# A change to a kernel

A Trainium2 kernel in raw Bass. Each change is traced through the code before it is run; then its result is given, and at the end why.

## The inputs

From the reference program:

~~~python
D_MODEL = 1024
BATCH = 1
SEQ = 512
DEPTH = 2
GRID_W = 64
CTX_LEN = 256
N_MOD = 6
LN_EPS = 1e-6
DEEPNORM_ALPHA = (2 * DEPTH) ** 0.25
DEEPNORM_BETA = (8 * DEPTH) ** -0.25
MLA_HEADS = 8
MLA_Q_RANK = 384
MLA_KV_RANK = 256
MLA_NOPE = 64
MLA_ROPE = 32
MLA_V = 64
MLA_SCALE = (MLA_NOPE + MLA_ROPE) ** -0.5
ROPE_BASE = 10000.0
ATTN_BLOCK = 128
GLA_HEADS = 4
GLA_DK = 64
GLA_DV = 128
GLA_GATE_RANK = 16
GLA_TAU = 16.0
GLA_CHUNK = 64
EV_WIDTHS = (MLA_Q_RANK, MLA_KV_RANK, MLA_ROPE,
             GLA_HEADS * GLA_DK, GLA_HEADS * GLA_DK, GLA_HEADS * GLA_DV, GLA_HEADS * GLA_DV,
             GLA_GATE_RANK, GLA_GATE_RANK)
EV_SPLITS = tuple(sum(EV_WIDTHS[:i + 1]) for i in range(len(EV_WIDTHS) - 1))
EV_IN = sum(EV_WIDTHS)
MIX_OUT = MLA_HEADS * MLA_V + GLA_HEADS * GLA_DV
RG_WIDTH = 1280
RG_BLOCKS = 10
RG_BW = RG_WIDTH // RG_BLOCKS
RG_CONV = 4
RG_CONV_LEFT = 2
RG_C = 8.0
PEER_HEADS = 8
PEER_NK = 128
PEER_N = PEER_NK * PEER_NK
PEER_TOPK = 16
~~~

The reference program's inputs, by name, type and shape:

~~~text
x: float32 [1, 512, 1024]
c: float32 [1, 1024]
ctx: float32 [1, 256, 1024]
c_ctx: float32 [1024]
mod_w: float32 [2, 1024, 6144]
mod_b: float32 [2, 6144]
ln_g: float32 [2, 2, 1024]
ln_b: float32 [2, 2, 1024]
ev_w_in: float32 [1, 1024, 2240]
ev_q_norm: float32 [1, 384]
ev_kv_norm: float32 [1, 256]
ev_w_uq: float32 [1, 384, 768]
ev_w_ukv: float32 [1, 256, 1024]
ev_gla_wa2: float32 [1, 2, 16, 256]
ev_gla_ba: float32 [1, 2, 256]
ev_gla_norm: float32 [1, 512]
ev_w_out: float32 [1, 1024, 1024]
od_w_in: float32 [1, 1024, 2560]
od_conv_w: float32 [1, 4, 1280]
od_conv_b: float32 [1, 1280]
od_gate_w: float32 [1, 2, 2, 10, 128, 128]
od_gate_b: float32 [1, 2, 2, 1280]
od_lambda: float32 [1, 2, 1280]
od_w_out: float32 [1, 1280, 1024]
peer_wq: float32 [2, 1024, 2048]
peer_k1: float32 [2, 128, 128]
peer_k2: float32 [2, 128, 128]
peer_u: float32 [2, 16384, 1024]
peer_v: float32 [2, 16384, 1024]
~~~

## The kernel

This version passes the check below. Parts that the changes do not touch are left out, as marked.

~~~python
from contextlib import ExitStack, contextmanager
from itertools import count
import itertools
import numpy as np
import concourse.bass as bass
from concourse import mybir
F32 = mybir.dt.float32
F16 = mybir.dt.float16
I32 = mybir.dt.int32
U32 = mybir.dt.uint32
ALU = mybir.AluOpType
ACT = mybir.ActivationFunctionType
AX = mybir.AxisListType
P = 128
D = 1024
KD = D // P
SEQ, CTX = 512, 256
TOK = CTX + SEQ
TILES = TOK // P
# ... lines 20 to 25 left out
HEADS, Q_RANK, KV_RANK, NOPE, ROPE, V_DIM = 8, 384, 256, 64, 32, 64
# ... lines 27 to 38 left out
def signals(nc, *names):
# ... lines 40 to 43 left out
    sems = [nc.alloc_semaphore(f"{n}_{stage}") for n in names]
# ... lines 45 to 65 left out
def modulation_vectors(nc, io, mods, ones, cond, H, ident):
    with ExitStack() as c:
        sb = lambda n, s: c.enter_context(nc.sbuf_tensor(n, s, F32))
# ... lines 69 to 71 left out
        with signals(nc, "cond_in", "bias_in", "silu_done", "prod", "added", "stored", "rows_in",
                     *[f"w_in{j}" for j in range(FIRST)]) as sems:
            cond_in, bias_in, silu_done, prod, added, stored, rows_in = sems[:7]
# ... lines 75 to 113 left out
def modulate_columns(nc, mods, H, hh, hl, ident, layer, shift, first_tile, tag):
    o_sh, o_sc = (layer * N_MOD + shift) * D, (layer * N_MOD + shift + 1) * D
    tiles = list(range(first_tile, TILES))
    with ExitStack() as c:
# ... lines 118 to 120 left out
        with signals(nc, "vec_in", "scaled", "modulated", "turned", "high_done", "low_done") as (
                vec_in, scaled, modulated, turned, high_done, low_done):
            with nc.Block() as block:
# ... lines 124 to 157 left out
                def _(act):
                    for i, t in enumerate(tiles):
                        act.wait_ge(turned, i + 1)
                        nc.scalar.activation(hh[:, :, i * P:i * P + P], pt[i % 2][:, :, :], ACT.Copy).then_inc(high_done, 1)
def three_products(high, low, by_high, by_low):
    return (high, by_high), (high, by_low), (low, by_high)
class TableSplit:
# ... lines 165 to 173 left out
    def store(self, sp, i):
# ... lines 175 to 185 left out
    def high(self, act, i):
# ... lines 187 to 190 left out
        self.nc.scalar.activation(self.cut[b][:, 0, :], self.raw[r], ACT.Copy).then_inc(self.high_made, 1)
# ... lines 192 to 210 left out
def project_l0(nc, io, hh, hl, PT, V, parts):
    with ExitStack() as c:
        sb = lambda n, s, d=F32: c.enter_context(nc.sbuf_tensor(n, s, d))
# ... lines 214 to 220 left out
        ps = [c.enter_context(nc.psum_tensor(f"pps{j}", [P, 1024], F32)) for j in range(2)]
        pv = [c.enter_context(nc.psum_tensor(f"ppv{j}", [P, 512], F32)) for j in range(2)]
        with signals(nc, "wv_in", "wv_high", "wv_cut", "v_prod", "v_copied", "w_in0", "w_in1", "w_cut", "prod", "copied",
# ... lines 224 to 228 left out
            with nc.Block() as block:
# ... lines 230 to 245 left out
                def _(pool):
# ... lines 247 to 251 left out
                    with pool.Fori(1, N_PROJ // 2) as it:
                        step.base, step.n = it * 2 - 1, 0
                        for j in range(2):
                            pool.wait_ge(w_in[j], it * 16 + 16)
                            pool.wait_ge(prod, it * 2 + (j + 1))
# ... lines 257 to 259 left out
                def _(pe):
                    pe.sem_inc(prod, 2)
                    with pe.Fori(0, N_PROJ // 2) as it:
                        for j in range(2):
# ... lines 264 to 270 left out
                            last.then_inc(prod, 1)
# ... lines 272 to 281 left out
                def _(act):
                    act.sem_inc(copied, 2)
                    for j in range(2):
                        act.wait_ge(w_in[j], 16)
                        nc.scalar.activation(wh[j][:, :, :], w[j][:, :, :], ACT.Copy).then_inc(w_high, 1)
                    act.dma_start(wv[:, :, :], io["ev_w_v"]).then_inc(wv_in, 16)
                    for x, group in enumerate(groups):
                        if 1 <= x <= N_PROJ:
                            act.wait_ge(prod, x + 2)
                            nc.scalar.activation(PT[:, x - 1, :], ps[(x - 1) % 2][:, 0:TOK], ACT.Copy).then_inc(copied, 1)
# ... lines 292 to 311 left out
def latent_norms(nc, io, PT, ones, ident):
    with ExitStack() as c:
        sb = lambda n, s: c.enter_context(nc.sbuf_tensor(n, s, F32))
# ... lines 315 to 324 left out
        with signals(nc, "ln_in", "squared", "summed", "rooted", "placed", "spread", "own", "eps_set") as (
                ln_in, squared, summed, rooted, placed, spread, own, eps_set):
            with nc.Block() as block:
# ... lines 328 to 332 left out
                def _(pe):
                    for j, (k0, k1) in enumerate(groups):
                        pe.wait_ge(squared, j + 1)
# ... lines 336 to 346 left out
                def _(act):
                    act.wait_ge(eps_set, 1)
                    for j, rank in enumerate((Q_RANK, KV_RANK)):
                        act.wait_ge(summed, j + 1)
                        nc.scalar.activation(roots[:, j * TILES:j * TILES + TILES], sums[j][:, :], ACT.Sqrt, scale=1.0 / rank,
                                             bias=eps[:, :]).then_inc(rooted, 1)
                @block.vector
                def _(dve):
                    step = InOrder(dve, own)
                    nc.vector.memset(eps[:, :], EPS).then_inc(eps_set, 1)
                    for k0, k1 in groups:
                        nc.vector.tensor_tensor(sq[:, k0:k1, :], PT[:, k0:k1, :], PT[:, k0:k1, :], ALU.mult).then_inc(squared, 1)
# ... lines 359 to 375 left out
def attention(nc, io, PT, MIX, ident, halves, HS, parts):
    PAIRS = HEADS // 2
    STEPS = HEADS * TILES
    W_Q, W_K = 3 * P, 2 * NOPE
    with ExitStack() as c:
        sb = lambda n, s: c.enter_context(nc.sbuf_tensor(n, s, F32))
# ... lines 382 to 394 left out
        ps = lambda n, s: c.enter_context(nc.psum_tensor(n, s, F32))
        A = [ps(f"at_A{j}", [P, 1024]) for j in range(2)]
        T = ps("at_T", [P, 1024])
# ... lines 398 to 404 left out
        with signals(nc, *names) as (cs_in, wv_in, w_in0, w_in1, q_done, k_done, v_done, q_copied, k_copied, v_copied, roped, score, maxed,
# ... lines 406 to 414 left out
            with nc.Block() as block:
# ... lines 416 to 433 left out
                def _(pe):
# ... lines 435 to 461 left out
                    def scores(n):
                        h, i = place(n)
                        if n >= 2:
                            pe.wait_ge(exped, n - 1)
# ... lines 466 to 469 left out
                    def turn(n):
# ... lines 471 to 475 left out
                        last.then_inc(turned, 1)
# ... lines 477 to 509 left out
                def _(act):
                    for g in range(PAIRS):
                        for s in range(2):
                            h = 2 * g + s
                            act.wait_ge(q_done, h + 1)
                            nc.scalar.activation(q[0:64, h, :], A[s][0:64, 0:TOK], ACT.Copy).then_inc(q_copied, 1)
                        act.wait_ge(k_done, g + 1)
                        for s in range(2):
                            nc.scalar.activation(k[2 * g + s][0:64, :], T[64 * s:64 * s + 64, 0:TOK], ACT.Copy).then_inc(k_copied, 1)
                        for t in range(2 * g, min(2 * g + 2, TILES)):
                            act.wait_ge(v_done, t + 1)
                            nc.scalar.activation(v[:, :, t, :], C[t % 2][:, :].rearrange("p (h d) -> p h d", d=V_DIM), ACT.Copy).then_inc(v_copied, 1)
                    act.wait_ge(roped, HEADS)
                    for n in range(STEPS + 1):
                        if n < STEPS:
                            act.wait_ge(maxed, n + 1)
                            if n >= 2:
                                act.wait_ge(turned, n - 1)
                            nc.scalar.activation(prob[n % 2][:, 0:keys(n)], A[n % 2][:, 0:keys(n)], ACT.Exp, scale=MLA_SCALE,
                                                 bias=small[:, n % 2, 1:2], accum_out=small[:, n % 2, 2:3]).then_inc(exped, 1)
                        if n >= 1:
                            o = n - 1
                            act.wait_ge(turned, o + 1)
                            if o >= 4:
                                act.wait_ge(av_done, o // 2 - 1)
                            nc.scalar.activation(probT[o % 4][:, 0:keys(o)], T[:, 0:keys(o)], ACT.Copy).then_inc(pt_copied, 1)
# ... lines 536 to 538 left out
                def _(dve):
# ... lines 540 to 549 left out
                    for n in range(STEPS + 3):
                        if 1 <= n <= STEPS:
                            e = n - 1
                            dve.wait_ge(exped, e + 1)
# ... lines 554 to 574 left out
def gla_decays(nc, io, mods, cond, HS, halves, PT, p, g):
    LIM = 80.0 * TAU
    with ExitStack() as c:
        sb = lambda n, s: c.enter_context(nc.sbuf_tensor(f"{n}{p}", s, F32))
# ... lines 579 to 598 left out
        with signals(nc, "loaded", "reset_set", "z_prod", "z_read", "logs", "mid_diff", "cum_done", "total_diff", "exp_done",
# ... lines 600 to 603 left out
            with nc.Block() as block:
# ... lines 605 to 641 left out
                def _(act):
                    step = InOrder(act, aown)
                    for d in range(2):
                        act.wait_ge(z_prod, d + 1)
                        nc.scalar.activation(z[:, d, :], Z[d][:, 0:TOK], ACT.Identity, bias=ba[:, p, d:d + 1]).then_inc(z_read, 1)
# ... lines 647 to 649 left out
                    nc.scalar.activation(az[:, :, :], az[:, :, :], ACT.Ln, bias=1.0).then_inc(logs, 1)
                    act.wait_ge(mid_diff, 1)
                    nc.scalar.activation(ex[:, :, :], z[:, :, :], ACT.Exp, scale=1.0 / TAU).then_inc(exp_done, 1)
                    act.wait_ge(ex_used, 2)
                    nc.scalar.activation(ex[:, :, :], z[:, :, :], ACT.Exp, scale=-1.0 / TAU).then_inc(exp_done, 1)
                    act.wait_ge(ex_used, 3)
                    nc.scalar.activation(ex[:, :, :], cum[:, :, :], ACT.Exp, scale=1.0 / TAU).then_inc(exp_done, 1)
                    act.wait_ge(ex_used, 5)
                    act.wait_ge(total_diff, 1)
                    nc.scalar.activation(ex[:, :, :], az[:, :, :], ACT.Exp, scale=1.0 / TAU).then_inc(exp_done, 1)
# ... lines 660 to 700 left out
def gla_states(nc, V, ident, p, g):
    with ExitStack() as c:
        kwr = c.enter_context(nc.sbuf_tensor(f"g_kwr{p}", [P, 2, TILES, P], F32))
        T = c.enter_context(nc.psum_tensor(f"g_T{p}", [P, 2, 4, P], F32))
        U = [c.enter_context(nc.psum_tensor(f"g_U{j}{p}", [P, 4, GDV], F32)) for j in range(4)]
        slot = lambda ch: U[2 * (ch % 2) + (ch // 2) // 4][:, (ch // 2) % 4, :]
        kw, S, dec = g["kw"], g["S"], g["dec"]
        with signals(nc, "turned", "copied", "update_done", "state_done", "own") as (turned, copied, update_done, state_done, own):
            with nc.Block() as block:
                @block.tensor
                def _(pe):
                    for d in range(2):
# ... lines 713 to 716 left out
                        last.then_inc(turned, 1)
# ... lines 718 to 729 left out
                def _(act):
                    for d in range(2):
                        act.wait_ge(turned, d + 1)
                        nc.scalar.activation(kwr[:, d, 0:4, :], T[:, 0, :, :], ACT.Copy).then_inc(copied, 1)
                        nc.scalar.activation(kwr[:, d, 4:6, :], T[:, 1, 0:2, :], ACT.Copy).then_inc(copied, 1)
# ... lines 735 to 746 left out
def gla_outputs(nc, io, V, MIX, keep, p, g, parts):
    with ExitStack() as c:
        SC = [[c.enter_context(nc.psum_tensor(f"g_SC{b}{d}{p}", [P, P], F32)) for d in range(2)] for b in range(2)]
        O = [c.enter_context(nc.psum_tensor(f"g_O{b}{p}", [P, P], F32)) for b in range(2)]
        qe, ke, qs, S, sc = g["qe"], g["ke"], g["qs"], g["S"], g["sc"]
        count = len(SPLIT_OUTPUTS)
        with signals(nc, "score", "kept", "out_done", "out_copied") as (score, kept, out_done, out_copied), \
                table_split(nc, io, parts, SPLIT_FIRST[2 + p], f"go{p}") as rows:
            with nc.Block() as block:
# ... lines 756 to 799 left out
                def _(act):
                    for n in range(2 * TILES):
                        h, t = divmod(n, TILES)
                        act.wait_ge(out_done, n + 1)
                        nc.scalar.activation(MIX[:, 4 + 2 * p + h, t * P:t * P + P], O[n % 2][:, :], ACT.Copy).then_inc(out_copied, 1)
                        if n in SPLIT_OUTPUTS:
                            rows.high(act, SPLIT_OUTPUTS.index(n))
def gla_norm_gate(nc, io, mods, PT, MIX, ones, ident, early):
    with ExitStack() as c:
        sb = lambda n, s: c.enter_context(nc.sbuf_tensor(n, s, F32))
# ... lines 810 to 815 left out
        with signals(nc, "loaded", "eps_set", "squared", "summed", "rooted", "gated", "weighed", "placed", "spread", "own") as (
                loaded, eps_set, squared, summed, rooted, gated, weighed, placed, spread, own):
            with nc.Block() as block:
# ... lines 819 to 825 left out
                def _(pe):
                    for h in range(GH):
                        pe.wait_ge(squared, h + 1)
# ... lines 829 to 837 left out
                def _(act):
                    for h in range(GH):
                        nc.scalar.activation(sq[:, h, :], MIX[:, 4 + h, :], ACT.Square).then_inc(squared, 1)
# ... lines 841 to 843 left out
                    nc.scalar.activation(roots[:, :], sums, ACT.Sqrt, scale=1.0 / GDV, bias=eps[:, :]).then_inc(rooted, 1)
# ... lines 845 to 865 left out
        sb = lambda n, s, d=F32: c.enter_context(nc.sbuf_tensor(n, s, d))
# ... lines 867 to 872 left out
             "S": sb("g_S", [P, 2, CHUNKS, GDV]),
# ... lines 874 to 905 left out
def project_and_norm(nc, io, mods, H, src, w_name, tiles, layer, which, tag, after=None, out=None, later=None, early={}, parts=None):
# ... lines 907 to 912 left out
    with ExitStack() as c:
        sb = lambda n, s: c.enter_context(nc.sbuf_tensor(f"{tag}_{n}", s, F32))
# ... lines 915 to 924 left out
        ps = [c.enter_context(nc.psum_tensor(f"{tag}_ps{j}", [P, D], F32)) for j in range(2)]
# ... lines 926 to 934 left out
        with signals(nc, "mvec_in", "shifting", "modulated", "turned", "high_done", "low_done", "vec_in", "prod", "read", "var_done", "rooted", "eps_set", "normed", "own", "stored",
# ... lines 936 to 941 left out
            with nc.Block() as block:
# ... lines 943 to 972 left out
                def _(pe):
                    def product(i):
                        if i >= 2:
                            pe.wait_ge(read, i - 1)
# ... lines 977 to 982 left out
                        last.then_inc(prod, 1)
                    def turn(i):
# ... lines 985 to 989 left out
                        last.then_inc(turned, 1)
# ... lines 991 to 1010 left out
                def _(act):
                    def high(i):
                        act.wait_ge(turned, i + 1)
                        nc.scalar.activation(hh[:, :, i * P:i * P + P], pt[i % 2][:, :, :], ACT.Copy).then_inc(high_done, 1)
                    act.wait_ge(eps_set, 1)
                    for i in range(n + 3):
                        if i < n:
                            act.wait_ge(var_done, i + 1)
                            nc.scalar.activation(mv[:, i % YB, 2:3], mv[:, i % YB, 1:2], ACT.Sqrt, bias=eps[:, :]).then_inc(rooted, 1)
# ... lines 1020 to 1024 left out
                def _(dve):
# ... lines 1026 to 1028 left out
                    def gather(i):
# ... lines 1030 to 1032 left out
                        if w_name:
                            dve.wait_ge(prod, i + 1)
# ... lines 1035 to 1037 left out
                        nc.vector.tensor_tensor(yi[:, :], f, vec[1 if t < CTX_TILES else 0][:, :], ALU.mult).then_inc(read, 1)
                        dve.wait_ge(read, i + 1)
# ... lines 1040 to 1044 left out
                    def scale(i):
# ... lines 1046 to 1051 left out
                    def modulate(i):
# ... lines 1053 to 1057 left out
                        if i >= 2:
                            dve.wait_ge(turned, i - 1)
# ... lines 1060 to 1072 left out
                    for i in range(n + 3):
                        if i < n:
                            gather(i)
                        if 1 <= i <= n:
                            scale(i - 1)
# ... lines 1078 to 1100 left out
def table_ring(nc, layer):
    with ExitStack() as c:
        ring = lambda n, d: [c.enter_context(nc.sbuf_tensor(f"ca_{n}{b}{layer}", [P, KD, P], d)) for b in range(RING)]
        ur, uh, ul = ring("ur", F32), ring("uh", F16), ring("ul", F16)
# ... lines 1105 to 1109 left out
def split_ring(nc, layer):
    with ExitStack() as c:
        us = [c.enter_context(nc.sbuf_tensor(f"ca_us{b}{layer}", [P, 2, KD, P], F16)) for b in range(SPLIT_RING)]
        yield SplitRing(us, c.enter_context(signals(nc, *[f"u_in{b}" for b in range(SPLIT_RING)])))
def peer_scores(nc, io, hh, hl, scores, layer, first_tile, ring, parts):
# ... lines 1115 to 1118 left out
    with ExitStack() as c:
        w = [c.enter_context(nc.sbuf_tensor(f"sc_w{j}{layer}", [P, KD, P], F32)) for j in range(2)]
        wh = [c.enter_context(nc.sbuf_tensor(f"sc_wh{j}{layer}", [P, KD, P], F16)) for j in range(2)]
        wl = [c.enter_context(nc.sbuf_tensor(f"sc_wl{j}{layer}", [P, KD, P], F16)) for j in range(2)]
# ... lines 1123 to 1127 left out
        S = [c.enter_context(nc.psum_tensor(f"sc_S{j}{layer}", [P, 8, P], F32)) for j in range(2)]
        with signals(nc, "keys_in", "w_in0", "w_in1", "q_prod", "q_copied", "s_prod", "s_copied", "stored0", "stored1",
                     "w_cut", "pown", "w_high") as (keys_in, w_in0, w_in1, q_prod, q_copied, s_prod, s_copied, stored0, stored1, w_cut, pown, w_high):
# ... lines 1131 to 1135 left out
            with nc.Block() as block:
# ... lines 1137 to 1158 left out
                def _(pool):
                    step = InOrder(pool, pown)
# ... lines 1161 to 1192 left out
                def _(act):
# ... lines 1194 to 1196 left out
                    for j in range(2):
                        act.wait_ge(w_in[j], 16)
                        nc.scalar.activation(wh[j][:, :, :], w[j][:, :, :], ACT.Copy).then_inc(w_high, 1)
                    for it in range(N // 2):
                        for j in range(2):
                            act.wait_ge(q_prod, it * 2 + (j + 3))
                            act.wait_ge(s_prod, it * 2 + (j + 1))
                            nc.scalar.activation(qT[j][:, 0:nt * P], Q[j][:, 0:nt * P], ACT.Copy).then_inc(q_copied, 1)
# ... lines 1205 to 1244 left out
def choose_and_activate(nc, io, ident, hh, hl, scores, gates, acts, chosen_rows, chosen_gates, layer, first_tile, kept, u_rows, dots, ring, parts):
# ... lines 1246 to 1251 left out
    B = 8
    STEPS = P // B
    TURNS = 2
    E = STEPS // TURNS
    ahead, beside, midway_at = {4: (11, 15, 9), 3: (17, 19, 12)}[nt]
    ready = parts is not None
    u_in = ring.u_in
    if not ready:
# ... lines 1260 to 1267 left out
    first_dots, by_step, BY_CHOICE = {1: ((24,), [1, 2] * (STEPS // 2), 16), 2: ((20, 26), [3, 3, 2, 3, 2, 3, 2, 3] * (STEPS // 8), 14)}[NG]
    FIRST_DOTS = sum(first_dots)
    upto_step = list(itertools.accumulate(by_step, initial=0))
    BY_STEPS = upto_step[STEPS]
    UG = 4
    BY_TILE = BY_STEPS + BY_CHOICE
    assert tail >= 0 and CT % 2 == 0 and pre % RING == 0 and (ready or CT % RING == 0)
    assert FIRST_DOTS + nt * BY_TILE - BY_CHOICE == SLOTS
    def chunk_of_dot(x):
# ... lines 1277 to 1279 left out
        if r < BY_STEPS:
            step = max(e for e in range(STEPS) if upto_step[e] <= r)
            return pre + ahead + n * CT + beside * (step + 1) // STEPS
        return pre + (n + 1) * CT + ahead * (r - BY_STEPS) // BY_CHOICE
    low_at = lambda x: max(0, (2 * STEPS * x - 2 * STEPS + beside) // (2 * beside))
    with ExitStack() as c:
        sb = lambda n, s, d=F32: c.enter_context(nc.sbuf_tensor(f"ca_{n}{layer}", s, d))
# ... lines 1287 to 1291 left out
        ids = sb("ids", [P, 2, PH, PTOP], F16)
# ... lines 1293 to 1295 left out
        row_f = sb("row_f", [P, PH * PTOP])
        col_f = sb("col_f", [P, 4, PH * PTOP])
        places2 = sb("places2", [P, 2, 2, PH * 8, 2], F16)
        picked = sb("picked", [P, 2 * PH * 8 * PTOP], F16)
        ex = sb("ex", [P, 2, PH, 8])
        sm = sb("sm", [P, PH, 2])
        tick = sb("tick", [1, 1])
        sel = sb("sel", [P, 3, PH * PTOP])
        iota = sb("iota", [P, P], F16)
        cols = sb("cols", [P, 4, P], F16)
        iota32 = sb("iota32", [P, P])
        iota2 = sb("iota2", [P, P, 2], F16)
# ... lines 1308 to 1313 stand in the diff
        hp = c.enter_context(nc.psum_tensor(f"ca_hp{layer}", [P, D], F32))
        G = [c.enter_context(nc.psum_tensor(f"ca_G{j}{layer}", [P, B, P], F32)) for j in range(2)]
# ... lines 1316 to 1325 stand in the diff
                def gates_of(n):
                    done = 0
                    for e in range(STEPS):
                        while done * STEPS < beside * (e + 1):
                            chunk(n, pre + ahead + done)
                            done += 1
                        step_of(n, e)
                def choices_of(n, last):
                    for x in range(ahead):
                        if last is not None:
                            for part in range(PARTS * x // ahead, PARTS * (x + 1) // ahead):
                                store(last, part)
                        chunk(n, pre + x)
                        if x == midway_at:
                            midway(n + NG)
                    choose(n)
                for x in range(pre):
                    chunk(0, x)
                    for g in range(NG):
                        if x == ((5, 15)[g] if NG > 1 else 3 * pre // 4):
                            begin(g)
                        if x == ((7, 18)[g] if NG > 1 else 3 * pre // 4 - 1):
                            midway(g)
                def between(n):
                    begin(n + NG)
                    gates_of(n)
                    choices_of(n + 1, n)
                choices_of(0, None)
                if unrolled:
                    for n in range(nt - 1):
                        between(n)
                else:
                    with eng.Fori(0, nt - 1) as n:
                        between(n)
                gates_of(nt - 1)
                for x in range(PARTS):
                    store(nt - 1, x)
                for x in range(tail):
                    chunk(nt, pre + x)
            with nc.Block() as block:
                @block.sync
                def _(sp):
                    if ready:
# ... lines 1369 to 1382 left out
                def _(pool):
                    def low(k, j):
                        if ready:
# ... lines 1386 to 1395 left out
                    def gather(x):
                        if x == UG - 1:
                            pool.wait_ge(rows_ready, 1)
                        elif x < UG:
                            pool.wait_ge(chosen, 1)
                        else:
                            pool.wait_ge(dotted, x - UG + 1)
                        if x % (PH * PTOP) == 0:
                            pool.wait_ge(chosen, x // (PH * PTOP) + 1)
                        pool.sem_inc(issuing, 1)
                        nc.gpsimd.indirect_dma_start(ug[x % UG][:, :], None, u_rows,
                                                     bass.IndirectOffsetOnAxis(ap=chosen_rows[:, x:x + 1], axis=0)).then_inc(ug_in[x % UG], 16)
                    issued = 0
                    for x in range(0 if ready else PCH):
                        if x >= RING:
                            low(x // RING, x % RING)
                        while issued < SLOTS and (pre if issued < UG else chunk_of_dot(issued - UG)) + 2 <= x:
# ... lines 1413 to 1418 left out
                def _(pe):
                    def chunk(n, x):
                        b, j = x % 2, x % RING
                        if ready:
# ... lines 1423 to 1433 left out
                            for x, (lhs, rhs) in enumerate(three_products(high, low, hh, hl)):
                                for a, w in spans:
                                    last = nc.tensor.matmul(A[b][:, a:a + w], lhs[:, k, :], rhs[:, k, a:a + w],
                                                            start=(k == 0 and x == 0), stop=(k == KD - 1 and x == 2))
                        last.then_inc(first_done, 1)
                    def choose(n):
                        pe.wait_ge(chosen, n + (1 + NG))
                        pe.wait_ge(read, n * STEPS + 2)
                        for x in range(3):
                            last = nc.tensor.transpose(T[:, x, :], sel[:, x, :], ident[:, :])
                        last.then_inc(turned, 1)
# ... lines 1445 to 1450 stand in the diff
                            for part in (1, 2):
                                last = nc.tensor.matmul(G[j][:, x, :], one(part), one(0), start=(part == 1), stop=(part == 2))
                        last.then_inc(prod, 1)
                    pe.sem_inc(first_done, RING)
                    nothing = lambda *_: None
                    schedule(pe, chunk, nothing, nothing, choose, gate_step, nothing, unrolled=True)
                @block.scalar
                def _(act):
                    def cast(n, x):
                        j = x % RING
                        act.wait_ge(u_in[j], n * (CT // RING * 16) + (x // RING * 16 + 16))
                        nc.scalar.activation(uh[j][:, :, :], ur[j][:, :, :], ACT.Copy).then_inc(u_split, 1)
                        if low_by[j] == "dma":
                            nc.scalar.activation(ul[j][:, :, :], ur[j][:, :, :], ACT.Copy, scale=-1.0).then_inc(u_split, 1)
                    def chunk(n, x):
                        b = x % 2
                        if not ready and not (isinstance(n, int) and (n * CT + x + RING - 1 >= PCH or n * CT + x == 0)):
                            cast(n, x + RING - 1)
                        act.wait_ge(first_done, n * CT + (x + 1 + RING))
                        act.wait_ge(act_stored[b], n * (CT // 2 * 16) + (x // 2 * 16 + 16))
                        nc.scalar.activation(ga[b][:, :], A[b][:, 0:NT], ACT.Gelu).then_inc(gelu_done, 1)
                        act.wait_ge(gelu_done, n * CT + (x + 3))
                        act.dma_start(acts[bass.ds(n * CT + x, 1), :, 0:NT].rearrange("o p t -> p (o t)"), ga[b][:, :]).then_inc(act_stored[b], 16)
                    def load_scores(n):
                        act.wait_ge(s_read, n + 1)
                        tile = TILES - 2 - n if isinstance(n, int) and n + 1 < NG else n + (first_tile + 1 - NG)
                        act.dma_start(s[:, :, :], scores[bass.ds(tile, 1)].rearrange("o p (h k) -> p (o h) k", h=2 * PH)).then_inc(score_in, 16)
# ... lines 1478 to 1489 stand in the diff
                        act.dma_start(gates[bass.ds(n + first_tile, 1), :, rows, :].rearrange("o b a t -> b (o a t)"), stage[:, rows, :].rearrange("p a t -> p (a t)")).then_inc(gate_stored, 16)
                    act.sem_inc(gelu_done, 2)
                    act.sem_inc(read, 2)
                    for b in range(2):
                        act.sem_inc(act_stored[b], 16)
                    act.sem_inc(gate_stored, 16)
# ... lines 1496 to 1502 stand in the diff
                @block.vector
                def _(dve):
                    step = InOrder(dve, own)
                    gstep = InOrder(dve, gown)
                    def settle():
                        step.wait()
                        step.mark(nc.vector.memset(tick[:, :], 0.0))
                    def low(n, x):
                        j = x % RING
                        if not ready and low_by[j] == "vector" and not (isinstance(n, int) and n * CT + x < RING):
                            dve.wait_ge(u_split, n * (CT // RING * split_upto[-1]) + (x // RING * split_upto[-1] + split_upto[j]))
# ... lines 1514 to 1534 left out
                    def dot_product(x):
                        if x > 0 and x % (PH * PTOP) == 0:
                            dve.wait_ge(dotted, x)
                            nc.vector.tensor_copy(hp[:, :], kept[x // (PH * PTOP)][:, :]).then_inc(rows_ready, 1)
                            dve.wait_ge(rows_ready, x // (PH * PTOP) + 1)
                        dve.wait_ge(ug_in[x % UG], x // UG * 16 + 16)
                        nc.vector.scalar_tensor_tensor(ug[x % UG][:, :], ug[x % UG][:, :], 1.0, hp[:, :], ALU.mult, ALU.mult,
                                                       accum_out=dots[:, x:x + 1]).then_inc(dotted, 1)
                    def pick_numbers(between):
                        where = pos[:, :, :, :].rearrange("p q h k -> p (q h k)")
                        pair = lambda x: x.rearrange("p (q n) -> p q n", q=2).unsqueeze(3).broadcast_to([P, 2, PH * 8, 2])
                        row, col = places2[:, :, 0, :, :], places2[:, :, 1, :, :]
# ... lines 1547 to 1551 left out
                        step.mark(nc.vector.tensor_copy(row, pair(row_f[:, :])))
# ... lines 1553 to 1558 left out
                        step(nc.vector.scalar_tensor_tensor(col, pair(col_f[:, 3, :]), -float(RECT_AT[3]), pair(col_f[:, 0, :]), ALU.add, ALU.max))
                        for q, among in enumerate((8, 16)):
# ... lines 1561 to 1563 left out
                            step(nc.vector.tensor_tensor(mask.rearrange("p n (a b) -> p n a b", b=2),
                                                         places2[:, q, :, :, :].rearrange("p s n b -> p (s n) b").unsqueeze(2).broadcast_to(shape),
                                                         iota[:, 0:among].rearrange("p (a b) -> p a b", b=2).unsqueeze(1).broadcast_to(shape), ALU.is_equal))
# ... lines 1567 to 1577 left out
                    def choices(n, tile, first_chunk, chunks, gathered=None, first_dot=0, dots_here=0):
# ... lines 1579 to 1598 left out
                        if n == 0:
                            dve.wait_ge(iota_in, 16)
                            gstep(nc.vector.tensor_copy(iota[:, :], iota32[:, :]))
                            gstep(nc.vector.tensor_copy(iota2[:, :, :], iota32[:, :].unsqueeze(2).broadcast_to([P, P, 2])))
# ... lines 1603 to 1617 left out
                        nc.vector.tensor_tensor(ex[:, :, :, :], best[:, :, :, :], best[:, 0, :, 0:1].unsqueeze(1).broadcast_to([P, 2, PH, 8]),
                                                ALU.subtract).then_inc(shifted, 1)
                        dve.wait_ge(shifted, n + 1)
# ... lines 1621 to 1624 left out
                        dve.wait_ge(exped, n + 1)
# ... lines 1626 to 1630 left out
                        dve.sem_inc(chosen, 1)
# ... lines 1632 to 1634 left out
                    dve.sem_inc(hot_done, 2)
                    dve.sem_inc(prod, 2)
                    def turn(n, k):
                        gstep.base, gstep.n = n * (STEPS * 2) + k * (E * 2) + 2, 0
                        for e in range(E):
                            j = e % 2
                            first = k * (E * B) + e * B
                            dve.wait_ge(prod, n * STEPS + k * E + (e + 1))
                            if e == 0:
                                dve.wait_ge(cols_done, n * 2 + 2)
                            shape = [P, B // 2, P, 2]
# ... lines 1646 to 1652 stand in the diff
                            for x in range(beside):
                                if low_at(x) == k * E + e:
                                    low(n, pre + ahead + x)
                            for x in range(upto_step[k * E + e], upto_step[k * E + e + 1]):
                                dot_product(FIRST_DOTS + n * BY_TILE + x)
                    def gates_of(n):
                        dve.wait_ge(turned, n + 1)
                        nc.vector.tensor_copy(cols[:, 0:3, :], T).then_inc(cols_done, 1)
                        dve.wait_ge(cols_done, n * 2 + 1)
                        nc.vector.tensor_tensor(cols[:, 3, :], T[:, 2, :], cols[:, 2, :], ALU.subtract).then_inc(cols_done, 1)
                        for k in range(TURNS):
                            turn(n, k)
                    choices(0, 0, 0, pre // NG, 0)
                    dve.wait_ge(rows_ready, 1)
# ... lines 1667 to 1677 left out
def combine_with_dots(nc, io, gates, acts, chosen_rows, chosen_gates, dots, ACC, layer, first_tile, mods, early, halves):
# ... lines 1679 to 1695 left out
    with ExitStack() as c:
        sb = lambda n, s, d=F32: c.enter_context(nc.sbuf_tensor(f"ex_{n}{layer}", s, d))
# ... lines 1698 to 1702 left out
        vh = [in_spare(1, 0, D), sb("vh", [P, GC, D], F16)]
        vl = [sb(f"vl{b}", [P, GC, D], F16) for b in range(2)]
        wh = [in_spare(0, b, NT) for b in range(2)]
        wl = [in_spare(0, 2, NT), sb("wl", [P, GC, NT], F16)]
# ... lines 1707 to 1714 left out
        with signals(nc, *names) as sems:
# ... lines 1716 to 1720 left out
            with nc.Block() as block:
# ... lines 1722 to 1777 left out
                def _(act):
                    def value(q, k, x):
                        act.wait_ge(v_in[q * GC + x], k * 16 + 16)
                        nc.scalar.activation(vh[q][:, x, :], vr[q][x][:, :], ACT.Copy).then_inc(v_high, 1)
                    def weight(g, q, x):
                        act.wait_ge(weighed, g * GC + (x + 1 + GC))
                        nc.scalar.activation(wh[q][:, x, :], ar[x][:, :], ACT.Copy).then_inc(w_high, 1)
# ... lines 1785 to 1802 left out
                    for b in range(GT):
                        nc.scalar.activation(ACC[:, TILES - 1 - b, :], sum_ps[b][:, :], ACT.Copy).then_inc(sum_copied, 1)
# ... lines 1805 to 1884 left out
def rglru(nc, io, hh, hl, MIX, rates, early):
    ZC, ZX = RG_LEFT, RG_LEFT + CTX + (RG_CONV - 1 - RG_LEFT) + RG_LEFT
    ZN = ZX + SEQ + (RG_CONV - 1 - RG_LEFT)
    with ExitStack() as c:
        sb = lambda n, s: c.enter_context(nc.sbuf_tensor(f"rg_{n}", s, F32))
        lam, dx, ds, du, dp = (sb(n, [P, RG_N, 2]) for n in ("lam", "dx", "ds", "du", "dp"))
        wp = [sb(f"wp{j}", [P, 2, KD, P]) for j in range(2)]
        ph, pl = ([c.enter_context(nc.sbuf_tensor(f"rg_{n}{j}", [P, 2, KD, P], F16)) for j in range(2)] for n in ("ph", "pl"))
# ... lines 1893 to 1899 left out
        ps = lambda n, s: c.enter_context(nc.psum_tensor(f"rg_{n}", s, F32))
        B = ps("B", [P, 512])
        Z = ps("Z", [P, 1024])
        G = [ps(f"G{g}", [P, 1024]) for g in range(2)]
        with signals(nc, "wp_in0", "wp_in1", "wg_in0", "wg_in1", "proj", "copied", "conv", "gate", "sig", "decayed",
# ... lines 1905 to 1919 left out
            with nc.Block() as block:
# ... lines 1921 to 1955 left out
                def _(pe):
# ... lines 1957 to 1967 left out
                    def branch(m, j):
                        pe.wait_ge(wp_cut, m * 4 + (2 * j + 6))
                        pe.wait_ge(copied, m * 4 + (2 * j + 2))
                        project(B[:, :], 0, j, CTX, SEQ).then_inc(branch_done, 1)
# ... lines 1972 to 1986 left out
                def _(act):
                    step = InOrder(act, aown)
                    def cast(m, j):
# ... lines 1990 to 1994 left out
                        for b in (1, 0):
                            if isinstance(m, int) and m * 2 + j + b == 0:
                                act.wait_ge(wp_in[0], 16)
                            nc.scalar.activation(ph[j][:, b], wp[j][:, b], ACT.Copy).then_inc(wp_high, 1)
                    def near(m, j):
                        act.wait_ge(proj, m * 4 + (2 * j + 2))
                        step.mark(nc.scalar.activation(z[j][:, ZC:ZC + CTX], Z[:, 0:CTX], ACT.Copy))
                        nc.scalar.activation(z[j][:, ZX:ZX + SEQ], Z[:, CTX:TOK], ACT.Copy).then_inc(copied, 1)
                    def branch(m, j):
                        act.wait_ge(branch_done, m * 2 + (j + 3))
                        act.wait_ge(y_done, m * 2 + (j + 1))
                        nc.scalar.activation(gb[j][:, :], B[:, :], ACT.Gelu).then_inc(copied, 1)
                    def far(m, j, following):
                        act.wait_ge(y_done, m * 2 + (j + 1))
                        for d in range(2):
                            act.wait_ge(gate, m * 4 + (2 * j + d + 1))
                            nc.scalar.activation(r[d][:, :], G[0][:, 0:TOK], ACT.Sigmoid, bias=cn[j][:, 9 + 2 * d:10 + 2 * d]).then_inc(sig, 1)
                            nc.scalar.activation(i[j][d][:, :], G[1][:, 0:TOK], ACT.Sigmoid, bias=cn[j][:, 10 + 2 * d:11 + 2 * d]).then_inc(sig, 1)
# ... lines 2013 to 2017 left out
                        for d in range(2):
                            nc.scalar.activation(a[j][d][:, :], r[d][:, :], ACT.Exp, scale=cn[j][:, 2 * d:2 * d + 1]).then_inc(decayed, 1)
                            nc.scalar.activation(a2[j][d][:, :], r[d][:, :], ACT.Exp, scale=cn[j][:, 13 + d:14 + d])
                            nc.scalar.activation(t[j][d][:, :], r[d][:, :], ACT.Tanh, scale=cn[j][:, 2 * d + 1:2 * d + 2]).then_inc(decayed, 1)
                        for d in range(2):
                            act.wait_ge(squared, m * 4 + (2 * j + d + 1))
# ... lines 2024 to 2030 left out
                    nc.scalar.activation(dx[:, :, :], dx[:, :, :], ACT.Exp, scale=-1.0).then_inc(exped, 1)
# ... lines 2032 to 2034 left out
                def _(dve):
# ... lines 2036 to 2059 left out
                    def far(m, j, following):
# ... lines 2061 to 2067 left out
                        for d in range(2):
                            dve.wait_ge(decayed, m * 8 + (4 * j + 2 * d + 2))
                            nc.vector.scalar_tensor_tensor(t[j][d][:, :], a2[j][d][:, :], 1.0, t[j][d][:, :], ALU.add, ALU.mult).then_inc(squared, 1)
                            dve.wait_ge(squared, m * 4 + (2 * j + d + 1))
# ... lines 2072 to 2088 left out
                    def decay_rates():
                        step = InOrder(dve, rated)
                        v = lambda t: t[:, :, :]
                        dve.wait_ge(exped, 1)
# ... lines 2093 to 2116 left out
def peer(nc, io, mods, dram, H, kept, hh, hl, ident, layer, first_tile, after=None, out=None, later=None, parts=None):
# ... lines 2118 to 2133 left out
def build(nc, io, out):
    with ExitStack() as c:
        sb = lambda n, s: c.enter_context(nc.sbuf_tensor(n, s, F32))
# ... lines 2137 to 2146 left out
        parts = nc.dram_tensor("u_parts", [PCH, P, 2, D], F16, kind="Internal").ap()
# ... lines 2148 to 2180 left out
def more_inputs(give, a, k_major, swap):
    n_freq = ROPE // 4
    inv = np.power(np.float32(10000.0), -np.arange(n_freq, dtype=np.float32) / np.float32(n_freq)).astype(np.float32)
    row = np.repeat(np.arange(SEQ // 64, dtype=np.float32), 64)
    col = np.tile(np.arange(64, dtype=np.float32), SEQ // 64)
# ... lines 2186 to 2256 left out
~~~

## The check

Each version is built for the chip and then run in the instruction-level simulator with its race detector on. The run must end, and the outputs must be finite and agree with the reference within bounds. A version can fail by a data race, a semaphore race, a deadlock, NaN or inf, wrong values, a read of memory that it has not written, or a refusal by the build. The simulator fills memory that was never written with NaN and refuses most reads of bytes that still belong to an earlier tile.

## Change 1, to the kernel above

~~~diff
--- before.py
+++ after.py
@@ -1308,6 +1308,9 @@
         unused = [x[:, a:a + B // 2, (TOK - 2 * P):TOK].rearrange("p a (n b) -> p a n b", b=2) for x in (hh, hl) for a in (0, B // 2)]
         equal = unused[0:2]
         hot = [[sb(f"hot{j}{part}", [P, B // 2, P, 2], F16) for part in range(2)] + [unused[2 + j]] for j in range(2)]
+        if ready:
+            minus_first = iota32
+            squares = sb("squares", [P, B // 4, P, 2], F16)
         stage = sb("stage", [P, P, P])
         ug = [sb(f"ug{x}", [P, D]) for x in range(UG - 1)] + [HS]
         A = [c.enter_context(nc.psum_tensor(f"ca_A{b}{layer}", [P, 512], F32)) for b in range(2)]
@@ -1316,10 +1319,10 @@
         T = G[0][:, 0:3, :]
         names = ("act_stored0", "act_stored1", "issuing", "first_done", "gelu_done", "iota_in", "score_in", "s_read",
                  "shifted", "exped", "chosen", "turned", "cols_done", "hot_done", "prod", "read", "gate_stored",
-                 "own", "gown", "pown", "rows_ready", "dotted") + tuple(f"ug_in{x}" for x in range(UG))
+                 "own", "gown", "pown", "rows_ready", "dotted", "minus_made", "squared", "first_hot") + tuple(f"ug_in{x}" for x in range(UG))
         with signals(nc, *names) as (
                 act_stored0, act_stored1, issuing, first_done, gelu_done, iota_in, score_in, s_read,
-                shifted, exped, chosen, turned, cols_done, hot_done, prod, read, gate_stored, own, gown, pown, rows_ready, dotted, *ug_in):
+                shifted, exped, chosen, turned, cols_done, hot_done, prod, read, gate_stored, own, gown, pown, rows_ready, dotted, minus_made, squared, first_hot, *ug_in):
             act_stored = (act_stored0, act_stored1)
             u_src = io["peer_u"][layer]
             def schedule(eng, chunk, begin, midway, choose, step_of, store, unrolled=False):
@@ -1445,6 +1448,8 @@
                     def gate_step(n, e):
                         j = e % 2
                         pe.wait_ge(hot_done, n * STEPS + (e + 3))
+                        if ready:
+                            pe.wait_ge(first_hot, n * (2 * STEPS) + (2 * e + 2))
                         pe.wait_ge(read, n * STEPS + (e + 1))
                         for x in range(B):
                             one = lambda part: hot[j][part][:, x // 2, :, x % 2]
@@ -1478,12 +1483,34 @@
                     def exponentials(n):
                         act.wait_ge(shifted, n + 1)
                         nc.scalar.activation(ex[:, :, :, :], ex[:, :, :, :], ACT.Exp).then_inc(exped, 1)
+                    def make_first_hot(n, e):
+                        j = e % 2
+                        act.wait_ge(prod, n * STEPS + (e + 1))
+                        for h in range(2):
+                            for x in range(B // 2):
+                                token = e * B + h * (B // 2) + x
+                                nc.scalar.activation(squares[:, x // 2, :, x % 2], iota[:, :], ACT.Square,
+                                                     bias=minus_first[:, token:token + 1]).then_inc(squared, 1)
+                            act.wait_ge(squared, n * (STEPS * B) + (e * B + (h + 1) * (B // 2)))
+                            nc.scalar.activation(hot[j][0][:, h * (B // 4):(h + 1) * (B // 4), :, :], squares[:, :, :, :], ACT.Relu,
+                                                 scale=-1.0, bias=1.0).then_inc(first_hot, 1)
+                    def begin_gates(n):
+                        if not ready:
+                            return
+                        act.wait_ge(gown, 2)
+                        act.wait_ge(turned, n + 1)
+                        nc.scalar.activation(minus_first[:, :], T[:, 0, :], ACT.Copy, scale=-1.0).then_inc(minus_made, 1)
+                        act.wait_ge(minus_made, n + 1)
+                        for e in range(2):
+                            make_first_hot(n, e)
                     def gate_step(n, e):
                         if e == 0:
                             act.wait_ge(gate_stored, n * (16 * PARTS) + 16)
                         act.wait_ge(prod, n * STEPS + (e + 3))
                         nc.scalar.activation(stage[:, :, e * B:e * B + B], G[e % 2][:, :, :].rearrange("p x i -> p i x"),
                                              ACT.Copy).then_inc(read, 1)
+                        if ready and e + 2 < STEPS:
+                            make_first_hot(n, e + 2)
                     def store(n, part):
                         act.wait_ge(read, n * STEPS + (STEPS + 2))
                         rows = slice(part * (P // PARTS), (part + 1) * (P // PARTS))
@@ -1496,7 +1523,7 @@
                     act.dma_start(s[:, :, :], scores[TILES - 1].rearrange("p (h k) -> p h k", h=2 * PH)).then_inc(score_in, 16)
                     act.dma_start(iota32[:, :], io["iota"]).then_inc(iota_in, 16)
                     nc.scalar.activation(hp[:, :], HS[:, :], ACT.Copy).then_inc(rows_ready, 1)
-                    schedule(act, chunk, load_scores, exponentials, lambda n: None, gate_step, store)
+                    schedule(act, chunk, load_scores, exponentials, begin_gates, gate_step, store)
                     for b in range(2):
                         act.wait_ge(act_stored[b], 8 * PCH + 16)
                     act.wait_ge(gate_stored, 16 * PARTS * nt + 16)
@@ -1646,7 +1673,8 @@
                             row = iota2[:, :, :].unsqueeze(1).broadcast_to(shape)
                             col = lambda x: cols[:, x, bass.ds(first, B)].rearrange("p (a b) -> p a b", b=2).unsqueeze(2).broadcast_to(shape)
                             gstep.mark(nc.vector.tensor_tensor(equal[j], row, col(1), ALU.is_equal))
-                            nc.vector.tensor_tensor(hot[j][0][:, :, :, :], row, col(0), ALU.is_equal)
+                            if not ready:
+                                nc.vector.tensor_tensor(hot[j][0][:, :, :, :], row, col(0), ALU.is_equal)
                             gstep.wait()
                             gstep(nc.vector.tensor_tensor(hot[j][2], equal[j], col(3), ALU.mult))
                             nc.vector.tensor_tensor(hot[j][1][:, :, :, :], equal[j], col(2), ALU.mult).then_inc(hot_done, 1)
~~~

### Trace

1. The hunks, in order.
 - Allocation: when `ready`, `minus_first` names `iota32`, and `squares` is [P, 2, P, 2] F16.
 - Signals: `minus_made`, `squared` and `first_hot` are added to names and targets at matching positions.
 - PE `gate_step`: an extra wait on `first_hot`.
 - ACT: `make_first_hot` and `begin_gates` are new, and `gate_step` gains a call for `e + 2`.
 - ACT schedule: `begin_gates` takes the slot of the lambda.
 - DVE `turn`: `hot[j][0]` is written only when not `ready`.

2. Space and shapes. `squares` takes 2·128·2·2 = 1024 bytes per partition. The total cannot be formed from the printed lines, and the growth is small. Its index `[:, x // 2, :, x % 2]` with x = 0..3 stays in range. The Relu output slice `h*2:(h+1)*2` of the 4-wide `hot[j][0]` gives 2·128·2, the shape of `squares`.

3. Do the values match the removed comparison? DVE put token `first + 2a + b` at [a, i, b]. ACT puts token e·8 + 4h + x at a = 2h + x//2, b = x%2, and 2a + b = 4h + x. With (e, h, x) = (0,0,0) the token is 0; with (7,1,2) it is 62; with (15,1,3) it is 127. These agree. The value is relu(1 − (i − first)²): 1 on equality, and at most 0 before the Relu for any other integer. The largest square, 16129, is finite in F16, and its rounding still leaves a result of 0.

4. Who writes `iota` and frees `iota32`? DVE at n == 0 runs `gstep(... iota ... iota32)` and `gstep(... iota2 ... iota32)`. The later base `n * (STEPS * 2) + k * (E * 2) + 2` shows that exactly two increments precede the turns. ACT's `act.wait_ge(gown, 2)` therefore follows both reads and the write of `iota`. The DMA that fills `iota32` came before DVE's `iota_in` wait. The printed lines show no later read of `iota32` as the iota, and the overwrite is covered.

5. `minus_first` is [P, P] F32. ACT writes it from T[:, 0, :] after `turned >= n + 1`, then waits `minus_made >= n + 1` before using it as a bias: 1, 2, up to nt. The Copy for tile n+1 follows tile n's Squares, each of which was awaited through `squared`. That reuse is ordered.

6. `squared` counts. Each step adds 8, so a tile adds 16·8 = 128. Step 0 waits for 4, 8; step 7 for 60, 64; step 15 for 124, 128; tile 1 starts at 132. The wait before each Relu covers exactly its four Squares, which closes the same-engine read after write that the Trainium skill's Vector page also reports as stale for a ScalarE accumulator output used as the next scale.

7. Can Square of the next half overwrite `squares` under the previous Relu? No wait on `first_hot` stands between them on ACT. Both are ScalarE instructions on a queue that the Trainium skill's PSUM page calls strict FIFO. The earlier instruction streams its inputs first, so the order of reads before later writes rests on the engine's own queue. The skill does not state the write-after-read case outright, so a little risk stays here.

8. `hot[j][0]` reuse. DVE adds 2 to `prod` at the start. PE's step e − 2 brings it to 16n + (e − 1) + 2 = 16n + e + 1, the value awaited by `make_first_hot`. For n = 0: e = 0 waits 1, e = 1 waits 2, e = 2 waits 3 (step 0 done), e = 15 waits 16 (step 13 done). PE has finished reading the slot each time.

9. `first_hot` adds two per step, 32 per tile. PE waits 32n + 2e + 2: 2 at e = 0, 16 at e = 7, 32 at e = 15, 34 for the next tile. Both Relus are covered. `hot_done` still covers parts 1 and 2, written by DVE.

10. Is there a deadlock through ACT blocking on `turned`? PE's `choose(n)` needs `chosen >= n + 1 + NG` and `read >= n * STEPS + 2`. ACT has issued `exponentials(n + NG)`, every earlier chunk and all earlier `gate_step` reads before `begin_gates(n)`. `choose` is at the same place in PE's schedule, so nothing it needs lies behind ACT's wait. Inside the gates, ACT's `gate_step(e)` waits `prod` 16n + e + 3, which needs hot slot e, made earlier. PE's step e + 2 then gets its hot from the call after that read. The last call is e = 13, making 15. No cycle appears, and the Fori form uses only affine n.

11. PSUM: T = `G[0][:, 0:3, :]` lies in one bank. After `turned`, DVE copies T to `cols` and ACT copies T[:, 0, :]; neither waits for the other. These are two reads, so no bytes can go stale. The Trainium skill's PSUM page says that two different engines reading one bank and quadrant together also collide on the chip. Whether the simulator's detector counts read against read is not fixed by the printed lines. PE's overwrite in step 0 needs `hot_done` (after DVE's reads) and `first_hot` (after `minus_made`), so no write meets either read.

12. Operands: ScalarE reads PSUM and SBUF legally; F16 outputs are in SBUF; the bias is [P, 1] F32. `ACT.Copy` with scale −1.0 and a bias of 1.0 match operand forms used elsewhere. Square and Relu are ordinary functions, and the build places the table loads.

13. Weighing: values, counts and progress all close. The riskiest new access is ACT's read of T beside DVE's read; against data hazards it is closed by PE's paired `hot_done` and `first_hot` waits, while the bank conflict of two reads remains the main way to fail. The forecast is a pass, with a race as the alternative.

Verdict before the run: it passes the check (chance of passing: 64 in 100).

### Result

The version failed with a data race.

~~~text
PsumBankConflict: PSUM bank conflict (core 0): Activation READ(ca_G00) and the earlier DVE READ(ca_G00) both use PSUM bank 4, partitions 0-31, and nothing orders them: the earlier instruction is DVE instruction #1195 and engine Activation is only synchronized with DVE instructions through #1191.
Prior Instruction I-13740 : DVE TensorTensor wait:S[cols_done_23]>=1 out=[dt.float16@ca_cols0_set+384:[[512, 128], [1, 128]]] in=[dt.float32@ca_G00_set+256:[[1024, 128], [1, 128]], dt.float16@ca_cols0_set+256:[[512, 128], [1, 128]]] op=AluOpType.subtract  update:S[cols_done_23]++1
Current Instruction I-11868 : ACT Activation wait:S[turned_23]>=1 out=[dt.float32@ca_iota320_set:[[128, 128], [1, 128]]] in=[dt.float32@ca_G00_set:[[1024, 128], [1, 128]], 0, -1, 0] func=ActivationFunctionType.Copy  update:S[minus_made_23]++1
~~~

## Trying a fix

Step 11 found it: DVE #1195 is the subtract reading T[:, 2, :] in bank 4; the ACT Copy waits only for turned_23 >= 1 and knows DVE through #1191. It needs both DVE reads finished, which cols_done >= 2n + 2 supplies.

~~~diff
--- before.py
+++ after.py
@@ -1500,4 +1500,5 @@
                         act.wait_ge(gown, 2)
                         act.wait_ge(turned, n + 1)
+                        act.wait_ge(cols_done, n * 2 + 2)
                         nc.scalar.activation(minus_first[:, :], T[:, 0, :], ACT.Copy, scale=-1.0).then_inc(minus_made, 1)
                         act.wait_ge(minus_made, n + 1)
~~~

Each tile adds two to cols_done, so 2n + 2 covers both DVE reads of T, and PE overwrites T only after first_hot. DVE reaches those reads on turned alone, before any prod wait, so no cycle should form. Later increments come from DVE in order. The remaining risk is a hidden fault: reuse of squares without a wait between a Relu and the next Squares, or a left-out line that reads iota32. Chance of passing: 80 in 100.

The patched version failed with a data race.

~~~text
RaceCondition: Single-core race (core 0)
WRITE(ca_squares0) without proper synchronization with prior op READ(ca_squares0) which is Activation instruction #466, but this WRITE is only synchronized with Activation instructions through #465.
Prior Instruction I-11877 : ACT Activation wait:S[squared_23]>=4 out=[dt.float16@ca_hot000_set:[[1024, 128], [1, 512]]] in=[dt.float16@ca_squares0_set:[[512, 128], [1, 512]], 1, -1, 0] func=ActivationFunctionType.Relu  update:S[first_hot_23]++1
Current Instruction I-11878 : ACT Activation out=[dt.float16@ca_squares0_set:[[512, 128], [2, 128]]] in=[dt.float16@ca_iota0_set:[[128, 128], [1, 128]], dt.float32@ca_iota320_set+4:[[128, 128], [1, 1]], 1, 0] func=ActivationFunctionType.Square  update:S[squared_23]++1
~~~

### A second try, on top of the first

The bank conflict is gone, so the first cause held; a second fault of the change, raised as a doubt in step 7, now shows. The prior operation, ACT #466, is the first Relu, which waits for squared_23 >= 4 and reads squares. The current one writes squares with a bias at iota32 offset 4 bytes, that is token 1, or with stride 2 elements, which is x = 0; the offset in elements would give token 4, the first Square of h = 1. Either way ACT is synchronized with itself only through #465, because no wait on first_hot follows the Relu. The same gap stands between halves, steps and tiles. While `squares` is reused, a repair must see each Relu complete before the next Square. Relu h of step e brings first_hot to 32n + 2e + h + 1; a wait for that count directly after it covers all three places.

~~~diff
--- before.py
+++ after.py
@@ -1495,4 +1495,5 @@
                             nc.scalar.activation(hot[j][0][:, h * (B // 4):(h + 1) * (B // 4), :, :], squares[:, :, :, :], ACT.Relu,
                                                  scale=-1.0, bias=1.0).then_inc(first_hot, 1)
+                            act.wait_ge(first_hot, n * (2 * STEPS) + (2 * e + h + 1))
                     def begin_gates(n):
                         if not ready:
~~~

The awaited counts are 1 and 2 at step 0, 31 and 32 at step 15, and 33 at the start of the next tile, matching one increment per Relu. ACT waits only for its own issued instruction, so no cycle forms, and PE's waits keep their counts. Copies into minus_first already follow awaited Squares. What remains is a fault behind this one, such as a left-out reader of iota32 or a changed value. Chance of passing: 84 in 100.

The patched version passed the check.

The first run after the patch confirms that `cols_done >= 2n + 2` ends the bank conflict; the last run confirms that awaiting each Relu ends the race on `squares`. The two waits cure both faults and passed together, though not run on a chip. They give up ACT's overlap with DVE's reads and the Relu's with the next Square.

- "offset 4 bytes, that is token 1" is false: offsets there count elements, so token 4.
- "and tiles" is false: `prod` 16n + 18 orders step 15's Relus.
- "on turned alone" omits DVE's own `cols_done` wait before the subtract.

## Why change 1 failed

The first fault is decided by the message and the PSUM page that step 11 cites: two engines on one bank and quadrant collide, reads against reads included, and different columns do not help. The first DVE copy is equally unordered. Before the change, ACT's first read of `G` followed `prod`, and PE's product waits for DVE's `hot_done`. That page reports error 1004 and wrong data from colliding readers, so a chip would be harmed when the reads overlap (not run).

The second fault's rule comes from its message: on ScalarE, an instruction that overwrites what an earlier one on the same engine reads must come after a wait or an explicit drain that follows that reader's completion, directly or through another engine. Issue order does not satisfy the detector, and the wait on `squared` covers the writers, not the Relu. Between steps, `prod` at 16n + e + 1 reaches only the Relus of step e − 2, not those of step e − 1. Whether a chip would let the Square write before the Relu has read is open: ScalarE's queue is in order, and no chip was run. For this fault the result shows only what the detector asks.

The trace in hindsight. Step 11 found the unordered reads of T by the two engines and then let them go. It says "These are two reads, so no bytes can go stale". The PSUM page it cites says colliding reads mostly return wrong data. ACT's wrong values would go into `minus_first`, and DVE's into `cols`. It also left open "Whether the simulator's detector counts read against read", although the page it cites includes ACT against DVE reads among the collisions; the check's list does not name bank conflicts, and the message settles that the detector counts them. The later `hot_done` and `first_hot` waits order PE's overwrite and do nothing between the two readers.

Step 13 repeats this and still forecasts a pass. `act.wait_ge(turned, n + 1)` beside DVE's `dve.wait_ge(turned, n + 1)` showed the missing order before any run.

Step 7 asked the right question about `squares` and rated it "a little risk". The second message shows that the detector does not accept the queue's order there. Step 13 dropped the doubt from its weighing, and the first fault hid it until it was mended.

Recounted, the values in steps 3, 6, 8 and 9 hold: 128 `squared` per tile, 16 for the `prod` wait at e = 15, and 32 `first_hot` per tile.

To carry over. When a change gives a second engine a read of a PSUM tile that another engine already reads, look for a wait, or a chain of waits, that orders the two readers by bank and quadrant. A shared wait on the producer does not order them, and disjoint columns or read-only access do not excuse it. When a change reuses a scratch buffer on one engine, look also for a wait, direct or through another engine, or an explicit drain, that puts its last reader's completion before the next write.
